# A change to a kernel

A Trainium2 kernel in raw Bass. Each change is traced through the code before it is run; then its result is given, and at the end why.

## The inputs

From the reference program:

~~~python
D_MODEL = 1024
BATCH = 1
SEQ = 256
DEPTH = 2
DEC_BATCH = 8
DEC_SEQ = 8
PAST_LEN = 2048
PAGE_SIZE = 128
SSD_HEAD_DIM = 64
SSD_WIDTH = D_MODEL
SSD_HEADS = SSD_WIDTH // SSD_HEAD_DIM
SSD_GROUPS = 2
SSD_STATE = 128
CONV_WIDTH = 4
CONV_DIM = SSD_WIDTH + 2 * SSD_GROUPS * SSD_STATE
SSD_CHUNK = 128
RET_HEADS = 4
RET_WIDTH = D_MODEL
RET_V_DIM = RET_WIDTH // RET_HEADS
RET_QK_DIM = RET_V_DIM // 2
RET_CHUNK = 128
ROPE_BASE = 10000.0
MIX_WIDTH = SSD_WIDTH + RET_WIDTH
IN_SIZES = (SSD_WIDTH, CONV_DIM, SSD_HEADS, RET_HEADS * RET_QK_DIM, RET_HEADS * RET_QK_DIM, RET_WIDTH, RET_WIDTH)
IN_DIM = SSD_WIDTH + CONV_DIM + SSD_HEADS + 2 * RET_HEADS * RET_QK_DIM + 2 * RET_WIDTH
N_MEM = 256
XA_HEADS = 4
XA_HEAD_DIM = D_MODEL // XA_HEADS
N_EGROUPS = 4
EXPERTS_PER_GROUP = 4
N_EXPERTS = N_EGROUPS * EXPERTS_PER_GROUP
TOP_K = 2
EXPERT_FF = D_MODEL // 2
RMS_EPS = 1e-6
kernel_name = 'hymba_ssd_retention_hmoe_decode_step'
~~~

The reference program's inputs, by name, type and shape:

~~~text
x_prompt: float32 [1, 256, 1024]
x_sample: float32 [8, 8, 1024]
mem_prompt: float32 [1, 256, 1024]
state_ssm: float32 [2, 8, 16, 64, 128]
state_conv: float32 [2, 8, 3, 1536]
state_ret: float32 [2, 8, 4, 128, 256]
cache_mem_k: float32 [2, 8, 256, 4, 256]
cache_mem_v: float32 [2, 8, 256, 4, 256]
norm_mix: float32 [2, 1024]
w_in: float32 [2, 1024, 5648]
conv_w: float32 [2, 4, 1536]
conv_b: float32 [2, 1536]
dt_bias: float32 [2, 16]
a_log: float32 [2, 16]
d_skip: float32 [2, 16]
ssd_gain: float32 [2, 1024]
ret_gain: float32 [2, 1024]
w_out: float32 [2, 2048, 1024]
norm_mem: float32 [2, 1024]
w_mq: float32 [2, 1024, 1024]
w_mk: float32 [2, 1024, 1024]
w_mv: float32 [2, 1024, 1024]
w_mo: float32 [2, 1024, 1024]
norm_ffn: float32 [2, 1024]
w_rg: float32 [2, 1024, 4]
b_rg: float32 [2, 4]
w_re: float32 [2, 1024, 16]
b_re: float32 [2, 16]
w_gate: float32 [2, 16, 1024, 512]
w_up: float32 [2, 16, 1024, 512]
w_down: float32 [2, 16, 512, 1024]
norm_final: float32 [1024]
~~~

## The kernel

This version passes the check below. Parts that the changes do not touch are left out, as marked.

~~~python
from contextlib import ExitStack
import numpy as np
import concourse.bass as bass
from concourse import mybir
F32 = mybir.dt.float32
ACT = mybir.ActivationFunctionType
ALU = mybir.AluOpType
AX = mybir.AxisListType
P = 128
DEPTH = 2
D = 1024
KD = D // P
SEQ = 256
DB, DS = 8, 8
NS = DB * DS
T = SEQ + NS
PAST = 2048
H, HD, G, N = 16, 64, 2, 128
CW = 4
CC = 12
RH, DK, DV = 4, 128, 256
# ... lines 22 to 32 left out
BANK = 512
TOK0 = [0, 128, 256]
TOKN = [128, 128, 64]
# ... lines 36 to 47 left out
GB = DB // 4
LG = 4 * DS
TILE0 = [0, 128, 256, 256 + LG]
# ... lines 51 to 68 left out
def layout_of(sizes):
    at, n = {}, 0
    for name, size in sizes:
        at[name] = n
# ... lines 73 to 94 left out
    half = DK // 2
# ... lines 96 to 122 left out
def build(nc, stream, params, consts, x_in, mem_in, y_out, st_out, conv_out, mk_out, mv_out):
    with ExitStack() as ctx:
        def sb(name, *shape):
            return ctx.enter_context(nc.sbuf_tensor(name, [P, *shape], F32))
        def sem(name):
            return ctx.enter_context(nc.semaphore(name))
# ... lines 129 to 134 left out
        work = sb("work", work_n)
        states_out = sb("states_out", 2, 2048)
# ... lines 137 to 154 left out
        psum = ctx.enter_context(nc.psum_tensor("psum", [P, 8, BANK], F32))
# ... lines 156 to 166 left out
        decays = view(work, 5120, 2, BANK)
        decays_of = [decays, view(k_mem[:].rearrange("p a b -> p (a b)"), 1024, 2, BANK)]
        xbc = view(work, 6724, CC, T)
        kq = view(work, 10564, 2 * RH, T)
        v_tok = view(work, 13124, 3, D)
        x_tok = view(work, 16196, 3, D)
        conv_acc = view(work, 16196, 2, XOUT)
        dt_tmp = view(work, 16196 + 2 * XOUT, 6, T)
        b_tok = view(work, 19268, 3, G * N)
        k_tok = view(work, 20036, 3, RH * DK)
# ... lines 177 to 180 left out
        x_last = hflat[:, 0:D]
        b_last = hflat[:, D:D + G * N]
        q_dec_s = hflat[:, 1280:1536].rearrange("p (h t) -> p h t", h=RH)
        off_tok = hflat[:, 1536:1536 + D]
        v_last = states_out[:, 1, 0:D]
        k_last = states_out[:, 1, D:D + RH * DK]
        new_of = [states_out[:, 0, :], states_out[:, 1, :], work[:, 13124:13124 + 2048]]
        x_of = [x_tok[:, t, :] for t in range(3)] + [x_last]
# ... lines 189 to 194 stand in the diff
        wide = view(work, 5376, 3, GB * P)
        vt_mem = view(work, 16196, KD, M)
        v_mem = view(work, 0, 2, D)
# ... lines 198 to 200 left out
        o_tok = view(work, 12800, GB, D)
# ... lines 202 to 204 left out
        h_tok = view(work, 3072, 3, D)
        h_packed = view(work, 6144, 2, KD, 2 * CAP)
        picked = view(work, 8192, 2, 3, 2 * CAP)
        slot_rows = [view(work, 3072, D), view(work, 4096, D)]
        picked_ts = [view(work, at, T) for at in (8960, 5120, 5440, 5760)]
        hidden = view(work, 9280, 4 * P)
        hidden_t = view(work, 9792, FC, P)
        y_pair = view(work, 10304, D)
# ... lines 213 to 247 left out
        ident, ones = k_("ident", P), k_("ones", P)
# ... lines 249 to 261 left out
        s_proj = sem("s_proj")
# ... lines 263 to 271 left out
        s_t = sem("s_t")
        s_tout = [sem(f"s_tout{i}") for i in range(2)]
# ... lines 274 to 288 left out
        s_o = sem("s_o")
        s_oout = sem("s_oout")
# ... lines 291 to 298 stand in the diff
        s_offadd = sem("s_offadd")
        s_otok = sem("s_otok")
# ... lines 301 to 375 left out
        d_again = sem("d_again")
        s_tstore = sem("s_tstore")
# ... lines 378 to 383 stand in the diff
            return slots[slot_of(q)]
        def sum_bank(L, k):
# ... lines 386 to 390 left out
        def tok(t):
            return slice(TOK0[t], TOK0[t] + TOKN[t])
        def rows_in(t, half):
            return slice(0, P) if t < 2 else slice(NS * half, NS * (half + 1))
        TILES = [(0, slice(0, P)), (1, slice(0, P)), (2, slice(0, NS)), (2, slice(NS, P))]
        def cols(t):
            return slice(TILE0[t], TILE0[t] + LN[t])
        def rows_of(t):
            if t < 2:
# ... lines 400 to 406 stand in the diff
            return psum[:, 7, 0:M] if c >= 6 and c % 2 == 0 else psum[:, 4, M:2 * M]
        def place_of(step):
            return (step // 4, step % 4) if step < 8 else (step - 6, 0)
        def heads_of(t):
            hb = BANK // LN[t]
# ... lines 412 to 458 left out
        def _(pe):
# ... lines 460 to 491 left out
            def transposes(outs_ins):
                for o, i in outs_ins:
# ... lines 494 to 506 stand in the diff
                    if n < 2 * KD:
                        pe.wait_ge(s_vout, L * 2 * KD + n + 1)
                    else:
                        pe.wait_ge(s_evac, L * 29 + n - 2 * KD + 1)
                def project(q0, chunks, banks=4, src=h, gained=None):
                    nonlocal n_proj
                    for c in chunks:
# ... lines 514 to 520 left out
                        products(psum[:, n_proj % banks, 0:T], w, (c % 4) * SLAB, P, src, gained).then_inc(s_proj, 1)
# ... lines 522 to 524 left out
                project(Q_V, [0], src=x_gained, gained=L * NNORM)
                sums_of_squares(L, 0)
                project(Q_V, range(1, 8), src=x_gained)
# ... lines 528 to 533 left out
                for j in range(KD):
                    q = 32 * (j % 4)
                    mm = pe.matmul(psum[q:q + H, n_proj % 4, 0:T], w[:, j * H:(j + 1) * H], h[:, j, :],
                                   start=(j < 4), stop=(j >= 4), skip_group_check=True)
                    if j == 0:
                        first(mm)
                mm.then_inc(s_proj, 1)
                n_proj += 1
                nt = 0
# ... lines 543 to 550 left out
                def turn(group, t):
                    nonlocal nt
                    if nt >= 4:
                        pe.wait_ge(s_tout[nt % 2], turned_by(L, nt - 4))
                    b = 4 + nt % 4
                    for i, src in enumerate(group):
# ... lines 557 to 567 stand in the diff
                for t in range(3):
                    for half in range(2):
                        turn([xbc[:, 4 * half + i, :] for i in range(4)], t)
                for t in range(3):
                    turn([xbc[:, 8 + i, :] for i in range(2)], t)
                pe.wait_ge(s_dtv, (L + 1) * 4)
                pe.wait_ge(s_wide, L + 1)
                pe.wait_ge(s_tout[nt % 2], turned_by(L, nt - 4))
                b = 4 + nt % 4
                for t in range(4):
                    for i, src in enumerate((dt_row, acum_row)):
                        pe.transpose(psum[:, b, (4 * i + t) * H:(4 * i + t + 1) * H],
                                     src[0:H, cols(t)] if t < 2 else wide[0:H, i, (t - 2) * P:(t - 1) * P],
                                     ident[0:H, 0:H])
                for gb in range(GB):
                    mm = pe.transpose(psum[:, b, (8 + gb) * H:(9 + gb) * H], wide[0:H, 2, gb * P:(gb + 1) * P],
                                      ident[0:H, 0:H])
                mm.then_inc(s_t, 1)
                nt += 1
                def scores_cb(t):
                    for u in ((t,) if t < 2 else (2, 3)):
                        for g in range(G):
                            at = g * P + (u - t) * LG
                            for r, c in rows_of(u):
# ... lines 592 to 598 stand in the diff
                def project_memory(chunks):
                    nonlocal n_mem
                    for _ in range(chunks):
# ... lines 602 to 613 left out
                def chunk_states(t):
                    pe.wait_ge(s_xdec, L * 4 + t + 1)
                    for g in range(G):
                        mm = pe.matmul(psum[:, 2 + g, 0:BANK], b_tok[:, t, g * N:(g + 1) * N],
                                       x_tok[:, t, g * BANK:(g + 1) * BANK], start=True, stop=True)
                    mm.then_inc(s_cs, 1)
                def retention_scores(t):
                    for u in ((t,) if t < 2 else (2, 3)):
                        n = LN[u]
                        for r in range(RH):
                            at = (u - t) * RH * n + r * n
                            for s, c in rows_of(u):
# ... lines 626 to 639 stand in the diff
                    n = LN[t]
# ... lines 641 to 661 stand in the diff
                    if step == 4:
                        pe.wait_ge(s_csout, L * 2 + 1)
# ... lines 664 to 667 left out
                    for hh in range(hb):
# ... lines 669 to 671 left out
                        mm = pe.matmul(o, x_of[t][:, hd * HD:(hd + 1) * HD], dec[:, 0, hh * n:(hh + 1) * n],
                                       start=True, stop=(t != 1), skip_group_check=True)
                        if t == 1:
                            mm = pe.matmul(o, states_out[:, 0, hd * HD:(hd + 1) * HD],
                                           dec[:, 1, hh * n:(hh + 1) * n],
                                           start=False, stop=True, skip_group_check=True)
                    mm.then_inc(s_y, 1)
                for t in range(3):
# ... lines 680 to 687 left out
                    if t < 2:
                        for r in range(RH):
                            for e in range(2):
                                o = psum[:, 2 + r // 2, (r % 2) * 2 * P + e * P:(r % 2) * 2 * P + (e + 1) * P]
                                mm = pe.matmul(o, v_tok[:, t, r * DV + e * P:r * DV + (e + 1) * P],
                                               decays[:, 0, r * P:(r + 1) * P], start=True, stop=(t == 0),
                                               skip_group_check=True)
                                if t == 1:
                                    mm = pe.matmul(o, states_out[:, 0, 1024 + r * DV + e * P:1024 + r * DV + (e + 1) * P],
                                                   decays[:, 1, r * P:(r + 1) * P], start=False, stop=True,
                                                   skip_group_check=True)
                        mm.then_inc(s_o, 1)
                        for r in range(RH):
                            mm = pe.matmul(psum[:, r // 2, (r % 2) * DV:(r % 2 + 1) * DV],
                                           k_tok[:, t, r * DK:(r + 1) * DK], v_tok[:, t, r * DV:(r + 1) * DV],
                                           start=True, stop=True)
# ... lines 704 to 709 stand in the diff
                                    c = 2 * r + e
                                    at = (gb * RH + r) * LG
                                    mm = pe.matmul(psum[:, 7, c * NS + gb * LG:c * NS + (gb + 1) * LG],
                                                   v_of[2 + gb][:, r * DV + e * P:r * DV + (e + 1) * P],
                                                   decays[:, 0, at:at + LG], start=True, stop=True)
                        mm.then_inc(s_o, 1)
                def from_states(k):
# ... lines 717 to 722 left out
                    for i in range(RH if ret else G):
                        width = DV if ret else BANK
                        src = q_dec_s[:, i, :] if ret else xbc[:, 10 + i, tok(2)]
                        for j in range(4):
                            own = gb * LG + j * DS
                            a = j * 1024 + i * width
                            mm = pe.matmul(psum[32 * j:32 * j + DS, 5 + i * width // BANK,
                                                i * width % BANK:i * width % BANK + width],
                                           src[:, own:own + DS], w[:, a:a + width], start=True, stop=True,
                                           skip_group_check=True)
# ... lines 733 to 735 left out
                def turn_off(k):
                    pe.wait_ge(s_offtok, L * 4 + k + 1)
                    for c in range(KD):
                        mm = pe.transpose(psum[:, 5 + c // 4, (c % 4) * P:(c % 4 + 1) * P],
                                          off_tok[:, c * P:(c + 1) * P], ident)
# ... lines 741 to 743 left out
                def new_states(k, half):
                    ret, gb = STATES[k]
                    t = 2 + gb
                    u = 2 * k + half
                    if u > 0:
# ... lines 749 to 754 stand in the diff
                            if ret:
                                r = 2 * half + i
                                mm = pe.matmul(psum[:, j, i * DV:(i + 1) * DV], k_of[t][own, r * DK:(r + 1) * DK],
                                               v_of[t][own, r * DV:(r + 1) * DV], start=True, stop=True)
                            else:
                                mm = pe.matmul(psum[:, j, 0:BANK], b_of[t][own, half * N:(half + 1) * N],
                                               x_of[t][own, half * BANK:(half + 1) * BANK], start=True, stop=True)
# ... lines 762 to 776 left out
                for g in range(G):
# ... lines 778 to 802 left out
                for j in range(KD):
# ... lines 804 to 806 left out
                    for i in range(2 * KD):
# ... lines 808 to 810 left out
                        src = xbc[:, i, :] if i < KD else kq[:, i - KD, :]
# ... lines 812 to 819 left out
            def attention(L):
# ... lines 821 to 831 left out
                def scores(hp):
# ... lines 833 to 844 left out
                    for gb in range(GB):
# ... lines 846 to 849 left out
                        for rr in range(2):
                            for c in range(2):
                                k = 2 * (2 * hp + rr) + c
                                for b in range(4):
                                    own = SEQ + (4 * gb + b) * DS
# ... lines 855 to 885 left out
                def sample_out(hp):
                    pe.wait_ge(s_ptout, L * 8 + 4 * hp + 4)
                    for gb in range(GB):
# ... lines 889 to 891 left out
                        for rr in range(2):
                            for c in range(2):
                                for b in range(4):
                                    own = SEQ + gb * P + 32 * b
# ... lines 896 to 930 left out
            def moe(L):
                def turn_h(i):
# ... lines 933 to 935 left out
                    for c in range(4):
                        out, src = psum[rows_in(t, half), i % 5, c * P:(c + 1) * P], x_routed[:, 4 * half + c, tok(t)]
# ... lines 938 to 968 left out
                pe.matmul(psum[:, 7, 128:128 + 2 * E], k_("causal", P), sel[:, 0:2, :], start=True, stop=False,
                          skip_group_check=True)
# ... lines 971 to 975 left out
                pe.matmul(psum[:, 7, 128 + 2 * E:128 + 3 * E], ones, sel[:, 1, :], start=False, stop=True,
                          skip_group_check=True).then_inc(s_cnt, 1)
# ... lines 978 to 1150 left out
        def _(act):
            def square(L, k, j):
                if k == 0:
                    dst = h[:, j, :]
                else:
                    dst = squares[:, j % 2, :]
                    if j >= 2:
                        act.wait_ge(s_acc, (L * 2 + k - 1) * (KD - 2) + max(1, j - 2))
                act.activation(dst, x[:, j, :], ACT.Square, scale=D ** -0.5).then_inc(s_sq, 1)
# ... lines 1160 to 1166 left out
            def mixer(L):
# ... lines 1168 to 1174 left out
                def memory(chunks):
                    nonlocal n_mem
                    for _ in range(chunks):
                        c = n_mem
                        act.wait_ge(s_mkv, L * 16 + c + 1)
                        dst = k_mem[:, c, :] if c < KD else vt_mem[:, c - KD, :]
                        act.activation(dst, memory_out(c), ACT.Copy).then_inc(s_mkvout, 1)
                        n_mem += 1
                nt = 0
                def evac(dst, func=ACT.Copy, rows_=P, banks=4):
                    nonlocal n_evac
# ... lines 1186 to 1196 stand in the diff
                    b = n_evac % 4
                    act.activation(raw[:, c, CW - 1:XS0], psum[:, b, 0:SEQ], ACT.Copy)
                    act.activation(raw[:, c, XS0:XW].rearrange("p (b j) -> p b j", b=DB)[:, :, CW - 1:],
# ... lines 1200 to 1205 stand in the diff
                act.wait_ge(s_dtv, L * 4 + 1)
                act.activation(dt_tmp[0:H, 2, :], dt_tmp[0:H, 1, :], ACT.Exp, scale=-1.0).then_inc(s_dta, 1)
                act.activation(keep[0:H, 0:1], par[0:H, L, PAT["a_log"]:PAT["a_log"] + 1], ACT.Exp)
# ... lines 1209 to 1222 stand in the diff
                        act.activation(xbc[:, cc, 0:SEQ], a[:, 0:SEQ], ACT.Silu)
                        act.activation(xbc[:, cc, SEQ:T - DS].rearrange("p (b j) -> p b j", b=DB - 1),
                                       a[:, XS0:XS0 + 77].rearrange("p (b j) -> p b j", b=DB - 1)[:, :, 0:DS],
                                       ACT.Silu)
                        act.activation(xbc[:, cc, T - DS:T], a[:, XS0 + 77:XOUT], ACT.Silu).then_inc(s_silu, 1)
                for t in range(3):
# ... lines 1229 to 1249 stand in the diff
                    hb, banks = heads_of(t)
                    act.wait_ge(s_diff, L * 10 + step + 1)
                    dec = decays_of[step % 2]
                    if t == 1:
                        act.activation(dec[:, 1, :], bc_of[step % 2], ACT.Exp)
                    act.activation(dec[:, 0, :], dec[:, 0, :], ACT.Exp)
# ... lines 1256 to 1269 stand in the diff
                    if i < banks - 1:
                        continue
# ... lines 1272 to 1280 left out
                for t in range(3):
                    memory(1)
                    act.wait_ge(s_o, L * 3 + t + 1)
                    if t < 2:
                        act.activation(kq[:, :, tok(t)].rearrange("p (a b) t -> p a b t", a=2),
                                       psum[:, 2:4, :].rearrange("p a (b t) -> p a b t", b=4), ACT.Copy)\
                            .then_inc(s_oout, 1)
                    else:
# ... lines 1289 to 1294 stand in the diff
                def off_to_tok(k):
                    act.wait_ge(s_off, L * 4 + k + 1)
                    act.activation(off_tok.rearrange("p (a n) -> p a n", a=2), psum[:, 5:7, :], ACT.Copy)\
# ... lines 1298 to 1306 left out
                act.activation(h[:, :, 0:SEQ], xbc[:, 0:KD, 0:SEQ], ACT.Square, scale=DV ** -0.5)
                memory(1)
                act.wait_ge(s_gated, L * 2 + 2)
                act.activation(h[:, :, tok(2)], xbc[:, 0:KD, tok(2)], ACT.Square, scale=DV ** -0.5).then_inc(s_sq6, 1)
# ... lines 1311 to 1325 left out
                for j in range(KD):
                    if 2 <= j < 6:
                        i = j - 2
                        act.wait_ge(s_vt, L * 4 + i + 1)
                        act.activation(v_mem[:, i // 2, (i % 2) * BANK:(i % 2 + 1) * BANK], psum[:, 4 + i % 2, :],
                                       ACT.Copy).then_inc(s_vtout, 1)
# ... lines 1332 to 1334 left out
            def attention(L):
# ... lines 1336 to 1344 left out
                def prompt_out(hp):
                    for j in range(4 * hp, 4 * hp + 4):
                        act.wait_ge(s_xo, L * KD + j + 1)
                        act.activation(h[:, j, 0:SEQ], psum[:, 4 + j % 4, 0:SEQ], ACT.Copy).then_inc(s_xoout, 1)
# ... lines 1349 to 1363 left out
            def moe(L):
# ... lines 1365 to 1387 left out
                for p in range(PAIRS):
# ... lines 1389 to 1398 left out
                    act.activation(y_pair[:, 0:BANK], psum[:, 2, :], ACT.Copy).then_inc(s_y0, 1)
                act.wait_ge(s_spilt, L + 1)
                with act.If(act.value_load(spilt[P - 1:P, L:L + 1], min_val=0, max_val=1) > 0):
                    act.wait_ge(d_gt, L + 1)
                    act.activation(gate_row[0:E, :], psum[0:E, 5, 0:T], ACT.Copy).then_inc(d_grow, 1)
                    for e in range(E):
                        act.wait_ge(d_gb, L * E + e + 1)
                        act.activation(all_gates[:, e, :], psum[:, 6, 0:T], ACT.Copy).then_inc(d_gbout, 1)
# ... lines 1407 to 1425 left out
        def _(dve):
# ... lines 1427 to 1433 left out
            def gained(L, gain, dst, j):
                a = PAT[gain] + j
                dve.tensor_scalar(dst[:, j, :], x[:, j, :], par[:, L, a:a + 1], None, ALU.mult).then_inc(s_gain, 1)
# ... lines 1437 to 1451 left out
            def mixer(L):
# ... lines 1453 to 1460 left out
                def values(c):
                    dve.wait_ge(s_proj, L * 45 + c + 1)
# ... lines 1463 to 1472 left out
                for j in range(2 * RH):
                    dve.wait_ge(s_proj, L * 45 + KD + j + 1)
                    tmp = rot_tmp[:, j % 2, :]
                    own = psum[:, (KD + j) % 4, 0:T]
                    dve.tensor_tensor(tmp[0:half], own[half:P], sin[half:P], ALU.mult)
                    dve.tensor_tensor(tmp[half:P], own[0:half], sin[0:half], ALU.mult)
                    dve.tensor_tensor(kq[:, j, :], own, k_("cos", T), ALU.mult).then_inc(s_vout, 1)
# ... lines 1480 to 1504 left out
                dve.wait_ge(s_proj, L * 45 + 29)
# ... lines 1506 to 1536 left out
                for b in range(DB):
                    e = XS0 + (b + 1) * (CW - 1 + DS)
# ... lines 1539 to 1542 left out
                def per_row(a):
                    return a.rearrange("p (b j) -> p b j", j=DS)
                for i, src in enumerate((dt_row, acum_row, acum_row)):
                    a = per_row(src[0:H, tok(2)])
                    if i == 2:
                        a = a[:, :, DS - 1:DS].broadcast_to([H, DB, DS])
                    ins = dve.tensor_copy(wide[0:H, i, :].rearrange("p (b m j) -> p b m j", b=DB, j=DS),
# ... lines 1550 to 1564 stand in the diff
                    t, i = place_of(step)
                    hb, n = heads_of(t)[0], LN[t]
                    dve.wait_ge(s_y, L * 10 + step + 1)
                    for c in range(hb // 2):
                        ch = i * hb // 2 + c
                        a = PAT["d_skip"] + ch
                        ins = dve.scalar_tensor_tensor(out=xbc[:, ch, cols(t)], in0=xbc[:, ch, cols(t)],
# ... lines 1572 to 1600 left out
                for step in range(10):
# ... lines 1602 to 1604 left out
                    if i == 0 and t < 3:
                        dve.wait_ge(s_cb, L * 3 + t + 1)
                        cb = psum[:, 4, 0:G * P].rearrange("p (g l) -> p g l", g=G)
                        if t < 2:
                            dve.tensor_tensor(cbm[:], cb, k_("causal", P).unsqueeze(1).broadcast_to([P, G, P]),
                                              ALU.mult)
                        else:
                            dve.tensor_tensor(cbm[:, :, 0:NS].rearrange("p g (b l) -> p g b l", b=GB),
                                              cb[:, :, 0:NS].rearrange("p g (b l) -> p g b l", b=GB),
                                              k_("causal_s", LG).unsqueeze(1).unsqueeze(1).broadcast_to([P, G, GB, LG]),
# ... lines 1615 to 1621 left out
                    g0 = i * hb * G // H
# ... lines 1623 to 1625 left out
                    else:
                        e = e.rearrange("p (g h) l -> p g h l", g=G)
                        dve.tensor_tensor(e, e, cbm[:, :, (t - 2) * LG:(t - 1) * LG].unsqueeze(2)
                                          .broadcast_to([P, G, H // G, LG]), ALU.mult)
                    if t == 1:
                        dve.tensor_tensor(cd, cd, xbc[:, 10 + g0, tok(t)].unsqueeze(1)
# ... lines 1632 to 1643 stand in the diff
                    end = last[:, t, :] if t < 2 else last_tok[:, t - 2, :]
                    dve.tensor_tensor(decay_end[:], end, acum_tok[:, t, :], ALU.subtract)
                    dve.drain().then_inc(s_dec, 1)
                    dve.wait_ge(s_dece, L * 4 + t + 1)
                    dve.wait_ge(s_y, L * 10 + step + 1)
                    xt = x_of[t].rearrange("p (h d) -> p h d", h=H)
                    dve.tensor_tensor(xt, xt, decay_end[:].unsqueeze(2).broadcast_to([P, H, HD]), ALU.mult)\
                        .then_inc(s_xdec, 1)
                    if t == 1:
                        st = states_out[:, 0, 0:1024].rearrange("p (h d) -> p h d", h=H)
# ... lines 1654 to 1656 left out
                for t in range(3):
                    dve.wait_ge(s_score, L * 3 + t + 1)
                    if t < 2:
                        dve.tensor_tensor(decays[:, 0, :], psum[:, 5, :], k_("decay", RH * P), ALU.mult)
                        if t == 1:
                            dve.tensor_tensor(decays[:, 1, :].rearrange("p (h l) -> p h l", h=RH),
                                              kq[:, RH:2 * RH, tok(t)],
                                              k_("qdecay", RH * P).rearrange("p (h l) -> p h l", h=RH), ALU.mult)
                    else:
                        dve.tensor_tensor(decays[:, 0, 0:RH * NS].rearrange("p (b n) -> p b n", b=GB),
                                          psum[:, 5, 0:RH * NS].rearrange("p (b n) -> p b n", b=GB),
                                          k_("decay_s", RH * LG).unsqueeze(1).broadcast_to([P, GB, RH * LG]), ALU.mult)
                        dve.tensor_tensor(q_dec_s.rearrange("p h (b j) -> p h b j", b=DB),
# ... lines 1670 to 1675 stand in the diff
                                          .broadcast_to([P, RH, DK]), ALU.mult)
                    dve.drain().then_inc(s_decayed, 1)
                    if t == 1:
                        dve.wait_ge(s_kv, L * 2 + 2)
                        for r in range(RH):
                            st = states_out[:, 0, 1024 + r * DV:1024 + (r + 1) * DV]
# ... lines 1682 to 1713 left out
                def add_off(k):
                    ret, gb = STATES[k]
                    own = slice(SEQ + gb * LG, SEQ + (gb + 1) * LG)
                    dst = (kq[:, :, own] if ret else xbc[:, 0:KD, own]).rearrange("p c (b j) -> p c b j", b=4)
# ... lines 1718 to 1724 left out
                for k in range(4):
                    ret, gb = STATES[k]
                    quad(dve, L, Q_STATE[k])
                    if not ret:
                        dve.wait_ge(s_off, L * 4 + k + 1)
                        dve.tensor_tensor(off_tok.rearrange("p (g h d) -> p g h d", g=G, h=H // G),
                                          psum[:, 5:7, :].rearrange("p g (h d) -> p g h d", h=H // G),
                                          grown[:, gb, :].rearrange("p (g h) -> p g h", g=G).unsqueeze(3)
                                          .broadcast_to([P, G, H // G, HD]), ALU.mult).then_inc(s_offtok, 1)
# ... lines 1734 to 1812 left out
            def moe(L):
# ... lines 1814 to 1873 left out
                def rows_of_slots(p):
                    n_p = L * PAIRS + p
                    src = psum[:, 7 if p == 0 else 6, 0:T]
# ... lines 1877 to 1886 left out
                    dve.tensor_copy(picked_ts[p % 4], src).then_inc(s_ctout, 1)
# ... lines 1888 to 1917 left out
                for p in range(PAIRS):
# ... lines 1919 to 1931 left out
                    dve.tensor_copy(y_pair[:, BANK:], psum[:, 3, :]).then_inc(s_y1, 1)
# ... lines 1933 to 1977 left out
                attention(L)
                moe(L)
# ... lines 1980 to 1985 stand in the diff
                    pool.dma_start(flat[L, 4 * t:4 * t + 4].rearrange("i (h l) -> (i h) l", h=4),
                                   acum_row[0:H, cols(t)]).then_inc(s_flat, 16)
# ... lines 1988 to 1993 stand in the diff
                    pool.wait_ge(s_mkstore, 16 * L)
                for step in range(10):
                    if step >= 2:
                        pool.wait_ge(s_exp, L * 10 + step - 1)
# ... lines 1998 to 2004 stand in the diff
                for u in range(8):
                    pool.wait_ge(s_newst, L * 8 + u + 1)
# ... lines 2007 to 2011 left out
                for t in range(2):
                    pool.wait_ge(s_htout, L * 6 + 4 + t)
                    pool.dma_start(h_rows[L][tok(t), :], h_tok[:, t, :]).then_inc(s_rows, 16)
                pool.wait_ge(s_htout, L * 6 + 6)
                for half in range(2):
                    f = slice(half * BANK, (half + 1) * BANK)
                    pool.dma_start(h_rows[L][tok(2), f], h_tok[rows_in(2, half), 2, f]).then_inc(s_rows, 16)
# ... lines 2019 to 2031 left out
def kernel(x_prompt, x_sample, mem_prompt, state_ssm, state_conv, state_ret, cache_mem_k, cache_mem_v,
# ... lines 2033 to 2054 left out
    for l in range(DEPTH):
        z, xbc, dt, q, k, v, g = [w_in[l][:, offs[i]:offs[i + 1]] for i in range(7)]
        st = stream[l]
        for at, w in ((Q_V, v), (Q_K, k), (Q_Q, q), (Q_XBC, xbc), (Q_Z, z), (Q_G, g), (Q_OUT, w_out[l]),
                      (Q_MO, f(w_mo)[l])):
# ... lines 2060 to 2067 left out
        for k, (ret, gb) in enumerate(STATES):
# ... lines 2069 to 2102 left out
    outs = {"y_out": (P, KD, T), "st_out": (DEPTH, 1 + DB, P, 2048), "conv_out": (DEPTH, P, CC, (CW - 1) * (1 + DB)),
# ... lines 2104 to 2114 left out
    for k, (kind, gb) in enumerate(STATES):
# ... lines 2116 to 2125 left out
~~~

## The check

Each version is built for the chip and then run in the instruction-level simulator with its race detector on. The run must end, and the outputs must be finite and agree with the reference within bounds. A version can fail by a data race, a semaphore race, a deadlock, NaN or inf, wrong values, a read of memory that it has not written, or a refusal by the build. The simulator fills memory that was never written with NaN and refuses most reads of bytes that still belong to an earlier tile.

## Change 1, to the kernel above

~~~diff
--- before.py
+++ after.py
@@ -189,6 +189,10 @@
         b_of = [b_tok[:, t, :] for t in range(3)] + [b_last]
         v_of = [v_tok[:, t, :] for t in range(3)] + [v_last]
         k_of = [k_tok[:, t, :] for t in range(3)] + [k_last]
+        v_stage = states_out[0:NS, 0, 0:D]
+        x_stage = states_out[0:NS, 0, D:2 * D]
+        k_stage = states_out[0:NS, 1, 1536:1536 + RH * DK]
+        b_stage = states_out[0:NS, 1, 1536:1536 + G * N]
         flat = nc.dram_tensor("acum_flat", (DEPTH, 10, BANK), F32, kind="Internal").ap()
         h_rows = [nc.dram_tensor(f"h_rows{l}", (T, D), F32, kind="Internal").ap() for l in range(DEPTH)]
         bc_of = [work[:, 6144:6656], k_mem[:].rearrange("p a b -> p (a b)")[:, 512:1024]]
@@ -291,8 +295,11 @@
         s_kv = sem("s_kv")
         s_kvout = sem("s_kvout")
         s_wide = sem("s_wide")
-        s_late = sem("s_late")
-        s_lateout = sem("s_lateout")
+        s_cleared = sem("s_cleared")
+        s_moved_v = sem("s_moved_v")
+        s_moved_k = sem("s_moved_k")
+        s_moved_x = sem("s_moved_x")
+        s_moved_b = sem("s_moved_b")
         s_off = sem("s_off")
         s_offtok = sem("s_offtok")
         s_offt = sem("s_offt")
@@ -378,6 +385,7 @@
         s_ystore = sem("s_ystore")
         block = ctx.enter_context(nc.Block())
         NNORM = 3
+        TURNS = 19
         gam = gammas()
         def quad(eng, L, q):
             eng.wait_ge(loaded[slot_of(q)], 16 * (use_of(L, q) + 1))
@@ -400,7 +408,7 @@
                 return [(slice(0, P), cols(t))]
             return [(slice(32 * j, 32 * j + DS), slice(TILE0[t] + j * DS, TILE0[t] + (j + 1) * DS)) for j in range(4)]
         def turned_by(L, i):
-            return L * 11 + i // 2 + 1
+            return L * (TURNS // 2 + (i % 2 == 0)) + i // 2 + 1
         def memory_out(c):
             if c < 2:
                 return psum[:, 0, 0:M]
@@ -494,13 +502,7 @@
                     mm = pe.transpose(o, i, ident[0:i.shape[0], 0:i.shape[0]])
                 return mm
             def turned_rows(out, src, t):
-                if t < 2:
-                    return pe.transpose(out, src[:, cols(t)], ident)
-                for j in range(4):
-                    own = TILE0[t] + j * DS
-                    mm = pe.matmul(out[32 * j:32 * j + DS, :], src[:, own:own + DS], ident, start=True, stop=True,
-                                   skip_group_check=True)
-                return mm
+                return pe.transpose(out[0:TOKN[t], :], src[:, tok(t)], ident)
             def mixer(L):
                 n_proj = 0
                 def evacuated(n):
@@ -557,11 +559,11 @@
                         mm = turned_rows(psum[:, b, i * P:(i + 1) * P], src, t)
                     mm.then_inc(s_t, 1)
                     nt += 1
-                for t in range(4):
+                for t in range(3):
                     for half in range(2):
                         turn([zv[:, 4 * half + i, :] for i in range(4)], t)
                 project(Q_Z, range(2, 4))
-                for t in range(4):
+                for t in range(3):
                     turn([kq[:, i, :] for i in range(4)], t)
                 project(Q_Z, range(4, 8))
                 pe.wait_ge(s_silu, (L + 1) * CC)
@@ -592,7 +594,7 @@
                                 mm = pe.matmul(psum[r, 4, at:at + LN[u]], xbc[:, 8 + g, c], xbc[:, 10 + g, cols(u)],
                                                start=True, stop=True)
                     mm.then_inc(s_cb, 1)
-                for i in (20, 21):
+                for i in (TURNS - 2, TURNS - 1):
                     pe.wait_ge(s_tout[i % 2], turned_by(L, i))
                 evacuated(n_proj - 1)
                 n_mem = 0
@@ -626,14 +628,6 @@
                                 mm = pe.matmul(psum[s, 5, at:at + n], kq[:, r, c], kq[:, RH + r, cols(u)],
                                                start=True, stop=True)
                     mm.then_inc(s_score, 1)
-                def turn_late(i):
-                    if i < 2:
-                        for k in range(4):
-                            mm = turned_rows(psum[:, 2 + i, k * P:(k + 1) * P], xbc[:, 4 * i + k, :], 3)
-                    else:
-                        for g in range(G):
-                            mm = turned_rows(psum[:, 1, g * N:(g + 1) * N], xbc[:, 8 + g, :], 3)
-                    mm.then_inc(s_late, 1)
                 scores_cb(0)
                 for step in range(10):
                     t, i = place_of(step)
@@ -641,21 +635,15 @@
                     hb = heads_of(t)[0]
                     if step < KD:
                         project(Q_G, [step], banks=2)
-                        if step == KD - 1:
-                            turn_late(0)
-                            turn_late(1)
                     else:
                         if step == KD:
                             pe.wait_ge(s_mem, 16)
                             pe.wait_ge(s_evac, (L + 1) * 29)
-                            turn_late(2)
                         project_memory(1)
                         if step == 9:
                             pe.wait_ge(s_exp, L * 10 + 9)
                             retention_scores(0)
                     if i == 0 and t in (1, 2):
-                        if t == 2:
-                            pe.wait_ge(s_lateout, L * 3 + 2)
                         chunk_states(t - 1)
                     if step in (2, 6):
                         scores_cb((step + 2) // 4)
@@ -704,6 +692,7 @@
                         mm.then_inc(s_kv, 1)
                         retention_scores(t + 1)
                     else:
+                        pe.wait_ge(s_moved_v, 128 * (L + 1))
                         for gb in range(GB):
                             for r in range(RH):
                                 for e in range(2):
@@ -749,6 +738,7 @@
                         pe.wait_ge(s_newst, L * 8 + u)
                     else:
                         pe.wait_ge(s_xdec, (L + 1) * 4)
+                        pe.wait_ge(s_moved_b, 128 * (L + 1))
                     for i in range(2 if ret else 1):
                         for j in range(4):
                             own = slice(32 * j, 32 * j + DS)
@@ -1186,11 +1176,11 @@
                     act.wait_ge(s_proj, L * 45 + n_evac + 1)
                     act.activation(dst, psum[0:rows_, n_evac % banks, 0:T], func).then_inc(s_evac, 1)
                     n_evac += 1
-                def turned(dst, width):
+                def turned(dst, width, n=P):
                     nonlocal nt
-                    if nt < 12 or nt % 2 == 0:
-                        act.wait_ge(s_t, L * 22 + nt + 1)
-                        act.activation(dst, psum[:, 4 + nt % 4, 0:width], ACT.Copy).then_inc(s_tout[nt % 2], 1)
+                    if nt < 9 or nt % 2 == 0:
+                        act.wait_ge(s_t, L * TURNS + nt + 1)
+                        act.activation(dst, psum[0:n, 4 + nt % 4, 0:width], ACT.Copy).then_inc(s_tout[nt % 2], 1)
                     nt += 1
                 for c in range(CC):
                     act.wait_ge(s_proj, L * 45 + n_evac + 1)
@@ -1200,6 +1190,7 @@
                                    psum[:, b, SEQ:T].rearrange("p (b j) -> p b j", b=DB), ACT.Copy)\
                         .then_inc(s_evac, 1)
                     n_evac += 1
+                act.wait_ge(s_cleared, 1)
                 evac(dt_tmp[:, 5, :])
                 act.wait_ge(s_dtfold, L + 1)
                 act.activation(dt_tmp[0:H, 0, :], psum[0:H, 4, 0:T], ACT.Copy).then_inc(s_dtrow, 1)
@@ -1209,14 +1200,14 @@
                 act.wait_ge(s_dtv, L * 4 + 2)
                 act.activation(dt_tmp[0:H, 4, :], dt_tmp[0:H, 3, :], ACT.Ln)
                 act.drain().then_inc(s_dta, 1)
-                for t in range(4):
+                for t in range(3):
                     for half in range(2):
-                        turned(v_of[t][:, half * BANK:(half + 1) * BANK], BANK)
+                        turned((v_of[t] if t < 2 else v_stage)[:, half * BANK:(half + 1) * BANK], BANK, TOKN[t])
                 for c in range(8):
                     evac(zv[:, c, :], ACT.Silu)
                     if c == 3:
-                        for t in range(4):
-                            turned(k_of[t], BANK)
+                        for t in range(3):
+                            turned(k_of[t] if t < 2 else k_stage, BANK, TOKN[t])
                     for cc in range(c * 3 // 2, (c + 1) * 3 // 2):
                         act.wait_ge(s_conv, L * CC + cc + 1)
                         a = conv_acc[:, cc % 2, :]
@@ -1229,21 +1220,16 @@
                     for half in range(2):
                         if t == 0 and half == 0:
                             act.wait_ge(s_silu, (L + 1) * CC)
-                        turned(x_of[t][:, half * BANK:(half + 1) * BANK], BANK)
+                        turned((x_of[t] if t < 2 else x_stage)[:, half * BANK:(half + 1) * BANK], BANK, TOKN[t])
                 for t in range(3):
-                    turned(b_of[t], G * N)
-                act.wait_ge(s_t, L * 22 + nt + 1)
+                    turned(b_of[t] if t < 2 else b_stage, G * N, TOKN[t])
+                act.wait_ge(s_t, L * TURNS + nt + 1)
                 b = 4 + nt % 4
                 act.activation(head_tok[:], psum[:, b, 0:10 * H].rearrange("p (t h) -> p t h", t=10), ACT.Copy)\
                     .then_inc(s_tout[nt % 2], 1)
                 nt += 1
                 tables()
                 act.wait_ge(s_raw_free, L + 1)
-                def late(i):
-                    act.wait_ge(s_late, L * 3 + i + 1)
-                    dst, src = ((x_last[:, 0:BANK], psum[:, 2, :]), (x_last[:, BANK:], psum[:, 3, :]),
-                                (b_last, psum[:, 1, 0:G * N]))[i]
-                    act.activation(dst, src, ACT.Copy).then_inc(s_lateout, 1)
                 for step in range(10):
                     t, i = place_of(step)
                     n = LN[t]
@@ -1256,14 +1242,10 @@
                     act.drain().then_inc(s_exp, 1)
                     if step < KD:
                         evac(gate[:, step, :], banks=2)
-                        if step == KD - 1:
-                            late(0)
-                            late(1)
                     else:
-                        if step == KD:
-                            late(2)
                         memory(1)
                     if step == 4:
+                        act.wait_ge(s_moved_v, 128 * (L + 1))
                         act.wait_ge(s_cs, L * 2 + 1)
                         act.activation(states_out[:, 0, 0:1024].rearrange("p (a b) -> p a b", a=2),
                                        psum[:, 2:4, :], ACT.Copy).then_inc(s_csout, 1)
@@ -1289,6 +1271,7 @@
                         act.activation(kq[:, :, tok(2)], psum[:, 7, :].rearrange("p (c t) -> p c t", c=KD), ACT.Copy)\
                             .then_inc(s_oout, 1)
                     if t == 0:
+                        act.wait_ge(s_moved_x, 128 * (L + 1))
                         act.wait_ge(s_kv, L * 2 + 1)
                         act.activation(states_out[:, 0, 1024:2048].rearrange("p (a b) -> p a b", a=2),
                                        psum[:, 0:2, :], ACT.Copy).then_inc(s_kvout, 1)
@@ -1550,15 +1533,14 @@
                                           a.unsqueeze(2).broadcast_to([H, DB, 32 // DS, DS]))
                 ins.then_inc(s_wide, 1)
                 dve.wait_ge(s_silu, (L + 1) * CC)
-                outs = [(x_of, t, half * BANK, BANK) for t in range(3) for half in range(2)]
-                outs += [(b_of, t, 0, G * N) for t in range(3)]
-                for i in range(12, 21):
-                    if i % 2 == 1:
-                        dst, t, at, width = outs[i - 12]
-                        dve.wait_ge(s_t, L * 22 + i + 1)
-                        dve.tensor_copy(dst[t][:, at:at + width], psum[:, 4 + i % 4, 0:width])\
-                            .then_inc(s_tout[1], 1)
-                for i in (20, 21):
+                for i, dst in ((9, x_of[0][:, 0:BANK]), (11, x_of[1][:, 0:BANK]), (13, x_stage[:, 0:BANK]),
+                               (15, b_of[0]), (17, b_stage)):
+                    n, width = dst.shape
+                    if i == 17:
+                        dve.wait_ge(s_moved_k, 128 * (L + 1))
+                    dve.wait_ge(s_t, L * TURNS + i + 1)
+                    dve.tensor_copy(dst, psum[0:n, 4 + i % 4, 0:width]).then_inc(s_tout[1], 1)
+                for i in (TURNS - 2, TURNS - 1):
                     dve.wait_ge(s_tout[i % 2], turned_by(L, i))
                 dve.wait_ge(s_evac, L * 29 + 21)
                 def add_skip(step):
@@ -1632,12 +1614,14 @@
                                           .broadcast_to([P, hb, n]), ALU.mult)
                     dve.drain().then_inc(s_lm, 1)
                     if i == 2:
+                        if t == 1:
+                            dve.wait_ge(s_moved_x, 128 * L + 64)
                         times_dt(t + 1)
                     if step == KD:
                         dve.wait_ge(s_cs, L * 2 + 2)
                         st = states_out[:, 0, 0:1024].rearrange("p (a b) -> p a b", a=2)
                         dve.tensor_tensor(st, st, psum[:, 2:4, :], ALU.add).then_inc(s_csout, 1)
-                        dve.wait_ge(s_lateout, L * 3 + 2)
+                        dve.wait_ge(s_moved_x, 128 * (L + 1))
                         times_dt(3)
                     if i < banks - 1:
                         continue
@@ -1670,6 +1654,8 @@
                                           kq[:, RH:2 * RH, tok(2)].rearrange("p h (b j) -> p h b j", b=DB),
                                           k_("qdecay_s", RH * DS).rearrange("p (h j) -> p h j", h=RH).unsqueeze(2)
                                           .broadcast_to([P, RH, DB, DS]), ALU.mult)
+                    if t == 2:
+                        dve.wait_ge(s_moved_k, 128 * (L + 1))
                     for u in ((t,) if t < 2 else (2, 3)):
                         kt = k_of[u].rearrange("p (h d) -> p h d", h=RH)
                         dve.tensor_tensor(kt, kt, k_("kend" if t < 2 else "kend_s", RH).unsqueeze(2)
@@ -1980,6 +1966,15 @@
             normed(DEPTH, "norm_final")
         @block.gpsimd
         def _(pool):
+            def move(dst, stage, gb, moved):
+                for j in range(4):
+                    own = (4 * gb + j) * DS
+                    pool.dma_start(dst[32 * j:32 * j + DS, :], stage[own:own + DS, :]).then_inc(moved, 16)
+            pool.memset(v_tok[:, 2, :], 0.0)
+            pool.memset(states_out[:, 1, 0:D + RH * DK], 0.0)
+            pool.memset(k_tok[:, 2, :], 0.0)
+            pool.memset(x_tok[:, 2, :], 0.0).then_inc(s_cleared, 1)
+            pool.wait_ge(s_cleared, 1)
             for L in range(DEPTH):
                 pool.wait_ge(s_dtv, (L + 1) * 4)
                 for t in range(2):
@@ -1988,6 +1983,13 @@
                 for gb in range(GB):
                     pool.dma_start(flat[L, 8 + gb].rearrange("(h l) -> h l", h=H), acum_row[0:H, cols(2 + gb)])\
                         .then_inc(s_flat, 16)
+                for i in (4, 5):
+                    pool.wait_ge(s_tout[i % 2], turned_by(L, i))
+                for gb in range(GB):
+                    move(v_of[2 + gb], v_stage, gb, s_moved_v)
+                pool.wait_ge(s_tout[0], turned_by(L, 8))
+                for gb in range(GB):
+                    move(k_of[2 + gb], k_stage, gb, s_moved_k)
                 pool.wait_ge(s_raw_free, L + 1)
                 pool.wait_ge(s_flat, 64 * (L + 1))
                 if L > 0:
@@ -1998,7 +2000,17 @@
                     pool.dma_start(bc_of[step % 2], flat[L, step].unsqueeze(0).broadcast_to([P, BANK]))\
                         .then_inc(s_bc[step % 2], 16)
                     if step == 1:
+                        for i in (14, 17):
+                            pool.wait_ge(s_tout[i % 2], turned_by(L, i))
+                        move(x_of[2], x_stage, 0, s_moved_x)
+                        move(b_of[2], b_stage, 0, s_moved_b)
                         pool.dma_start(conv_out[L], conv_tail[:]).then_inc(s_tstore, 16)
+                    if step == KD:
+                        pool.wait_ge(s_proj, (L + 1) * 45)
+                        pool.wait_ge(s_moved_x, 128 * L + 64)
+                        pool.wait_ge(s_moved_b, 128 * L + 64)
+                        move(x_last, x_stage, 1, s_moved_x)
+                        move(b_last, b_stage, 1, s_moved_b)
                 pool.wait_ge(s_csout, L * 2 + 2)
                 pool.wait_ge(s_kvout, L * 2 + 2)
                 pool.dma_start(st_out[L, 0], states_out[:, 0, :]).then_inc(s_store[0], 16)
~~~

### Trace

1. Hunks in order.
- Views: four 64-row stages. v_stage is states_out slot 0 cols 0:1024 and x_stage is slot 0 cols 1024:2048. k_stage is slot 1 cols 1536:2048 and b_stage is slot 1 cols 1536:1792.
- Semaphores: s_late and s_lateout go; s_cleared and s_moved_v/k/x/b come. TURNS = 19, and turned_by is recounted.
- PE: `turned_rows` becomes one transpose of tok(t). The v and k loops go over 3 tiles. turn_late and the s_lateout wait are dropped. Waits on s_moved_v and s_moved_b are added.
- ACT: `turned` takes n rows. It waits s_cleared before dt_tmp[5], and s_moved_v and s_moved_x before writing states_out slot 0. late() is gone.
- DVE: odd turns 9 to 17, with waits on moved_k and moved_x.
- Pool: four memsets, then row moves by DMA, four per call.

2. Turn numbering. v is 0-5, k is 6-8, x is 9-14, b is 15-17, head is 18: 19 in all. Even turns per layer: 10. Odd turns: 9. `L * (TURNS // 2 + (i % 2 == 0)) + i // 2 + 1` gives, for L=1, i=0: 11; i=1: 10; i=17: 18. These match the totals. ACT takes `nt < 9 or nt % 2 == 0`. DVE takes 9 (x0 low), 11 (x1 low), 13 (x2 low), 15 (b0), 17 (b2), which are exactly the odd ones.

3. Can DVE's increment for turn 9 arrive before ACT's for turn 7 on s_tout[1]? DVE first waits `s_silu, (L + 1) * CC`. ACT's last silu comes at c=7, after its k turns at c==3. So ACT's 1, 3, 5 and 7 precede DVE's first, and the thresholds are unambiguous.

4. PSUM banks. Turn i uses 4+i%4, and from 4 on it waits for turn i-4. Head is in bank 6 and its explicit wait is turned_by(14). Afterwards PE waits for 17 and 18, which covers 15 and 16 as well, so banks 4, 5, 6 and 7 are drained before scores_cb. A [128,64] source transposes to [64,128] at partitions 0:64, with full ident. The evacuation reads psum[0:64] only, so nothing unwritten is read.

5. Removed waits. `s_lateout, L*3+2` protected banks 2 and 3 before chunk_states(1); no late turn writes them now. The chunk 0 result there is read by ACT at step 4, and PE has `pe.wait_ge(s_csout, L * 2 + 1)` at step 4. DVE's lateout wait is replaced by `s_moved_x, 128 * (L + 1)` before times_dt(3).

6. Move counts. One move is 4 DMAs, 64 increments; two are 128. v and k are waited at 128(L+1), the full total. The Trainium skill's DMA page warns that an intermediate value can be filled by a later DMA's engines. Is the wait at 128L+64 on x such a value? Pool waits both `s_moved_x, 128 * L + 64` and the moved_b twin before issuing the second group, so 64 can come only from the first four. The same holds at L=1, since 128 of layer 0 was consumed by DVE's step 8 wait.

7. Stage lifetimes. v_stage: Pool waits turns 4 and 5, which ACT issued in order after its earlier v turns; ACT overwrites cols 0:1024 only after `s_moved_v`. x_stage: turn 13 is DVE and 14 is ACT; Pool's waits on 14 and 17 cover both. ACT overwrites 1024:2048 after moved_x. k_stage against b_stage: they share columns, and DVE waits full moved_k before turn 17. b_stage against new_of[1]: PE waits full moved_b at u=0 before any state product, and the later result follows from it. v_last (0:1024) and k_last (1024:1536) of slot 1 do not touch 1536 and up.

8. First reads of the moved tiles. v_of[2], v_of[3]: PE waits moved_v in the t=2 branch. k: DVE waits moved_k at t==2, then scales, and PE reads after that. x_of[2]: times_dt(2) runs at step 6 after 64. b_of[2], b_of[3]: read only by own rows in new_states.

9. Padding rows. The y and retention products contract all 128 partitions, so rows 8-31 of each quadrant must be finite; causal_s and decay_s are masks. v_tok[:,2], states_out[:,1,0:1536], k_tok[:,2] and x_tok[:,2] are memset. b_tok padding is never contracted. x_last is hflat[:,0:D], filled by the norm, hence finite. In layer 1 the padding holds old finite values.

10. x_tok[:,2] spans work 18244..19268. XOUT is 344 (259 + 88 - 3), so dt_tmp begins at 16884; row 4 starts at 18164 and row 5 is 18484..18804. Both overlap the memset, and ACT waits `s_cleared` before writing row 5, and row 4 later. dt_tmp row 3 ends at 18164, clear of it. Row 5 leaves nonzero but finite values in the padding.

11. Is one increment on the fourth memset enough for all four? Each Q7 core takes Pool instructions in order, and an instruction completes when all eight cores are done. So the last one's completion covers the earlier ones, and `pool.wait_ge(s_cleared, 1)` orders the DMAs. SBUF fp32 memset is legal on Pool, as are these SBUF to SBUF DMAs; row partitions come from dim 0.

12. Could x_gained, rot_tmp or squares lie under a memset region at layer 0? Their view lines are left out, so this stays open. The s_cleared placement fits only the dt_tmp overlap.

13. x_last over h. Projections per layer: 8+8+12+1+8+8 = 45, so `s_proj, (L + 1) * 45` means every h reader is complete before the second x move.

14. Deadlock? Pool's k move needs s_dtv and ACT's turn 8, neither of which depends on DVE turn 17. At pool step 8, bc is issued before the s_proj wait. PE's 45th projection is at its step 7, which needs only bc up to 7. DVE's step 6 needs moves from pool step 1. ACT step 4 needs the v moves, issued before the bc loop. Pool step 9 waits s_exp for step 7 only. No cycle is found.

15. Layer 1 writes v_stage in slot 0 earlier than the former step 4 write. Layer 0's last store from slot 0 must be finished by then. The printed turn and step loops hold no s_store wait for either slot, though v_last in slot 1 was already written this early. Any such wait therefore sits in ACT's left-out opening or earlier engine work. Whether it covers slot 0 cannot be read here.

16. Weighing: no printed line shows a fault; counts, lifetimes and padding all close. The riskiest new access is the early stage write into states_out slot 0. Within a layer `s_moved_v` and `s_moved_x` close it; across layers it rests on unseen lines. If something breaks, a data race there or under a memset is the likeliest. The forecast is a pass.

Verdict before the run: it passes the check (chance of passing: 73 in 100).

### Result

The version passed the check. It also gave the right result on a Trainium2 chip.

## Why change 1 passed

A near version read memory that it had not written, or went out of bounds:

~~~text
RuntimeError: Attempt to read data for sbuf tensor work (id: 11) accessed memory that's partially uninitialized
~~~

From that version to this one:

~~~diff
--- before.py
+++ after.py
@@ -1972,5 +1972,6 @@
                     pool.dma_start(dst[32 * j:32 * j + DS, :], stage[own:own + DS, :]).then_inc(moved, 16)
             pool.memset(v_tok[:, 2, :], 0.0)
-            pool.memset(v_last, 0.0)
+            pool.memset(states_out[:, 1, 0:D + RH * DK], 0.0)
+            pool.memset(k_tok[:, 2, :], 0.0)
             pool.memset(x_tok[:, 2, :], 0.0).then_inc(s_cleared, 1)
             pool.wait_ge(s_cleared, 1)
~~~

The easy break is the padding of the third k tile. Each `move` fills only `dst[32 * j:32 * j + DS, :]`, so rows 8 to 31 of every 32-row group receive nothing. In the t == 2 pass DVE nevertheless runs `dve.tensor_tensor(kt, kt, ...)` for u in (2, 3) over all 128 partitions. In the kernel before the change, `turned(k_of[t], BANK)` copied all 128 PSUM rows and so wrote the padding. Now ACT writes 64 rows of `k_stage`.

`pool.memset(k_tok[:, 2, :], 0.0)` restores that first write for work columns 21060 to 21572. `pool.memset(states_out[:, 1, 0:D + RH * DK], 0.0)` does it for `k_last` as well as `v_last`. In `states_out` the near version cleared only `v_last`, and it had no memset of `k_tok`; its message reports a partially uninitialized read of `work`. The k_tok scaling is the likely reader, since the message names no instruction. `k_last` lies in `states_out` and would have been the next such read (not run).

The deciding rule comes from the check and the message: every row that an elementwise DVE instruction reads must have been written. The order holds in the code: `s_cleared` rises on the last Pool memset, Pool waits for it before any move, and DVE waits `s_moved_k, 128 * (L + 1)` before scaling.

The trace in hindsight. The forecast was right. Step 9 decided it by listing all four memsets. It tied them to products that "contract all 128 partitions" and did not name the DVE scaling as the reader of the k padding; the k operands of `new_states` take only `own` rows. Step 8 saw that scaling but not its row count.



Step 9 also guessed that `causal_s` and `decay_s` mask the padding. Steps 12 and 15 rested on left-out lines. The simulator pass settles both for that run: no race was reported under a memset or between layers in slot 0 of `states_out`. The right result on the chip is a separate fact and does not prove those orders there.

To carry over. When full-tile copies give way to staged row moves, list the rows that the moves leave unwritten and check that each later full-partition reader, elementwise scalings as well as matmuls, has an ordered first write for them in every destination buffer.
